# A change to a kernel

A Trainium2 kernel in Tile for eight cores. Each change is traced through the code before it is run; then its result is given, and at the end why.

## The inputs

From the reference program:

~~~python
D_MODEL = 1024
BATCH = 1
SEQ = 512
DEPTH = 2
N_META = 16
DN_HEADS = 4
DN_DK = 128
DN_DV = 128
DN_KEY = DN_HEADS * DN_DK
DN_VAL = DN_HEADS * DN_DV
CONV_W = 4
CHUNK = 64
SA_HEADS = 8
SA_DH = 64
SA_W = SA_HEADS * SA_DH
IDX_HEADS = 8
IDX_DH = 64
K_MAX = 256
Q_BLOCK = 128
ROPE_THETA = 10000.0
MIX_W = DN_VAL + SA_W
N_GROUPS = 4
EXP_PER_GROUP = 8
N_EXPERTS = N_GROUPS * EXP_PER_GROUP
TOP_K_IN_GROUP = 2
D_EXPERT = 256
DEEPNORM_ALPHA = (2.0 * DEPTH) ** 0.25
DEEPNORM_BETA = (8.0 * DEPTH) ** -0.25
SPLIT_SIZES = (DN_KEY, DN_KEY, DN_VAL, DN_VAL, DN_HEADS, DN_HEADS,
               SA_W, SA_W, SA_W, IDX_HEADS * IDX_DH, IDX_DH, IDX_HEADS)
SPLIT_POINTS = tuple(int(s) for s in np.cumsum(SPLIT_SIZES)[:-1])
D_IN_PROJ = int(sum(SPLIT_SIZES))
VALUE_COLS = (2, 8)
kernel_name = 'hybrid_deltanet_dsa_hmoe'
F32 = jnp.float32
_drawn_inputs = setup_float32
def setup_float32(seed: int = 0) -> dict:
    key = jax.random.key(0)
    ks = jax.random.split(key, 20)
    nrm = lambda k, shape, s: jax.random.normal(k, shape, F32) * s
    d_sc = D_MODEL ** -0.5
    col_scale = np.concatenate([np.full((s,), DEEPNORM_BETA if i in VALUE_COLS else 1.0, np.float32)
                                for i, s in enumerate(SPLIT_SIZES)])
    dt = jnp.exp(jax.random.uniform(ks[5], (DEPTH, DN_HEADS), F32, math.log(1e-3), math.log(1e-1)))
    return {
        'x': nrm(ks[0], (BATCH, SEQ, D_MODEL), 1.0),
        'meta_tokens': nrm(ks[1], (N_META, D_MODEL), 1.0),
        'w_in': nrm(ks[2], (DEPTH, D_MODEL, D_IN_PROJ), d_sc) * jnp.asarray(col_scale),
        'conv_w': nrm(ks[3], (DEPTH, CONV_W, 2 * DN_KEY + DN_VAL), CONV_W ** -0.5),
        'a_log': jnp.log(jax.random.uniform(ks[4], (DEPTH, DN_HEADS), F32, 1.0, 16.0)),
        'dt_bias': dt + jnp.log(-jnp.expm1(-dt)),
        'dn_norm_g': 1.0 + nrm(ks[6], (DEPTH, DN_DV), 0.02),
        'w_out': nrm(ks[7], (DEPTH, MIX_W, D_MODEL), MIX_W ** -0.5 * DEEPNORM_BETA),
        'ln1_g': 1.0 + nrm(ks[8], (DEPTH, D_MODEL), 0.02),
        'ln1_b': nrm(ks[9], (DEPTH, D_MODEL), 0.02),
        'w_grp': nrm(ks[10], (DEPTH, D_MODEL, N_GROUPS), d_sc),
        'b_grp': nrm(ks[11], (DEPTH, N_GROUPS), 0.01),
        'w_rtr': nrm(ks[12], (DEPTH, D_MODEL, N_EXPERTS), d_sc),
        'b_rtr': nrm(ks[13], (DEPTH, N_EXPERTS), 0.01),
        'w1': nrm(ks[14], (DEPTH, N_EXPERTS, D_MODEL, D_EXPERT), d_sc),
        'w3': nrm(ks[15], (DEPTH, N_EXPERTS, D_MODEL, D_EXPERT), d_sc),
        'w2': nrm(ks[16], (DEPTH, N_EXPERTS, D_EXPERT, D_MODEL), D_EXPERT ** -0.5 * DEEPNORM_BETA),
        'ln2_g': 1.0 + nrm(ks[17], (DEPTH, D_MODEL), 0.02),
        'ln2_b': nrm(ks[18], (DEPTH, D_MODEL), 0.02),
    }
def setup_float32(seed=0):
    import zlib
    import numpy as np
    out = dict(_drawn_inputs(seed))
    spreads = {}
    factors = {'dn_norm_g': 8.0, 'b_grp': 5.812, 'b_rtr': 6.286}
    for name, (base, spread) in spreads.items():
        noise = np.random.default_rng([zlib.crc32(name.encode()), seed]).standard_normal(out[name].shape)
        drawn = base * np.exp(spread * noise) if base else spread * noise
        out[name] = __import__('jax').numpy.asarray(drawn.astype(out[name].dtype))
    for name, factor in factors.items():
        out[name] = (out[name] * factor).astype(out[name].dtype)
    return out
def setup_inputs():
    return {k: jnp.asarray(v).astype(jnp.bfloat16) for k, v in setup_float32(0).items()}
~~~

## The kernel

This version passes the check below. Parts that the changes do not touch are left out, as marked.

~~~python
import numpy as np
import ml_dtypes
import concourse.bass as bass
from concourse import mybir
DBG = False
F32, F16, BF = mybir.dt.float32, mybir.dt.float16, mybir.dt.bfloat16
ACT = mybir.ActivationFunctionType
ALU = mybir.AluOpType
AX = mybir.AxisListType
L = 2
NT = 528
ALPHA = float((2.0 * L) ** 0.25)
NEG = -1e30
GROUPS = [list(range(8))]
OFF = 0
def input_shard_spec():
    e = ("core_a", "core_b", "hbm")
    return {
        "meta_tokens": (e, None),
        "w1": (None, e, None, None),
        "w3": (None, e, None, None),
        "w2": (None, e, None, None),
    }
def _tables():
    eye = np.eye(128)
# ... lines 26 to 51 left out
    f16 = np.concatenate([eye, perm, shift, hsum.reshape(128, 256), mk.reshape(128, 512), mkT.reshape(128, 512), cos, sin, np.tile(np.arange(64) - 1000 - OFF, (128, 1))], 1).astype(np.float16)
    triu = (r <= c).astype(np.float32)
    swap = np.zeros((128, 128), np.float32)
    swap[i, (i + 64) % 128] = 1.0
    f32 = np.concatenate([triu, triu, np.ones((128, 128)), swap, np.full((128, 10), -0.5)], 1).astype(np.float32)
    dm = np.concatenate([np.where(c > r, 0, NEG), np.where(c >= r, 0, NEG)], 1)
    cm = np.where(c <= r, 0, NEG)
    b16 = np.concatenate([eye, dm, cm], 1).astype(ml_dtypes.bfloat16)
# ... lines 60 to 74 left out
def kernel(tc, ins, outs):
    nc = tc.nc
    V, A, G, T, S = nc.vector, nc.scalar, nc.gpsimd, nc.tensor, nc.sync
# ... lines 78 to 80 left out
    def dbg(name, ap):
        if DBG:
            d = nc.dram_tensor("dbg_" + name, list(ap.shape), ap.dtype)
            G.dma_start(d[tuple(slice(None) for _ in ap.shape)], ap)
    from contextlib import ExitStack
    with ExitStack() as ctx:
        cst = ctx.enter_context(tc.sbuf_pool(name="cst", bufs=1))
# ... lines 88 to 90 left out
        s2 = ctx.enter_context(tc.sbuf_pool(name="s2", bufs=2))
        psA = ctx.enter_context(tc.psum_pool(name="psA", bufs=4))
        psm = ctx.enter_context(tc.psum_pool(name="psm", bufs=4))
        def sa(dt=F32):
            return psA.tile([128, 512 if dt == F32 else 1024], dt, tag="sa", name="sat")
        def sm(dt=F32):
            return psm.tile([128, 512 if dt == F32 else 1024], dt, tag="sm", name="smt")
        def after(a_, b_, sync=True):
            c = mybir.DependencyClass.Sync if sync else mybir.DependencyClass.NoSync
            tc.add_manual_dep(a_.ins, b_.ins.name, mybir.DependencyInfo(c, mybir.DependencyReason.DATA), reason="order")
        h = sb.tile([66, 1024], F32, name="h_own", tag="h", bufs=2)
        xn16 = sb.tile([66, 1024], F16, name="xn16", tag="xn16")
        hb = sb.tile([66, 1024], BF, name="hb", tag="h", bufs=2)
# ... lines 104 to 106 left out
        b16c = cst.tile([128, 512], BF, name="b16c")
        identb, dmask, cmask = b16c[:, 0:128], b16c[:, 128:384], b16c[:, 384:512]
        A.dma_start(identb, b16t[:, 0:128])
        A.dma_start(hb[64:66, :], ins["meta_tokens"][:, :])
        wi = wp.tile([128, 8, 584], BF, name="wi")
        S.dma_start(wi[:], ins["w_in"][0].rearrange("(p k) c -> p k c", k=8)[:, :, 3592:4176])
        hTo = s2.tile([128, 8, 66], F16, name="hTo")
# ... lines 114 to 118 left out
        c16 = cst.tile([128, 130], F16, name="c16")
        after(S.dma_start(c16[:], c16t[bass.ds(pid, 1)].rearrange("s p d -> (s p) d")), first)
        f16c = cst.tile([128, 3 * 128 + 256 + 1024 + 2 * NT + 64], F16, name="f16c")
        S.dma_start(f16c[:], f16t[:, :])
        ident, perm, shift = f16c[:, 0:128], f16c[:, 128:256], f16c[:, 256:384]
# ... lines 124 to 127 left out
        f32c = cst.tile([128, 522], F32, name="f32c")
        S.dma_start(f32c[:], f32t[:, :])
        triu2, triu, ones, swap, mhalf = f32c[:, 0:256], f32c[:, 0:128], f32c[:, 256:384], f32c[:, 384:512], f32c[:, 512:522]
        S.dma_start(b16c[:, 128:512], b16t[:, 128:512])
        coso, sino, selba = c16[:, 0:64], c16[:, 64:128], c16[:, 128:130]
        caus = cst.tile([128, 272], BF, name="caus")
        S.dma_start(caus[:], cbft[bass.ds(pid, 1)].rearrange("s p d -> (s p) d"))
        def load_small(l):
            cw = wp.tile([128, 3, 4], BF, name="cw")
# ... lines 137 to 139 left out
            with nc.allow_non_contiguous_dma(reason="small"):
# ... lines 141 to 143 left out
                hp = wp.tile([128, 4], BF, name="hp")
# ... lines 145 to 147 left out
                gb = wp.tile([128, 4, 8], BF, name="gb", bufs=2)
# ... lines 149 to 151 left out
        def load_win(l):
            wa = wp.tile([128, 8, 712], BF, name="wa")
# ... lines 154 to 156 left out
            else:
                wi_ = wp.tile([128, 8, 584], BF, name="wi")
# ... lines 159 to 162 left out
            def ld(eng, c0, n, src):
                eng.dma_start(wa[:, :, c0:c0 + n], wv[:, :, src])
# ... lines 165 to 172 left out
            cwf = wp.tile([128, 12], F32, name="cwf")
            V.tensor_copy(cwf[:], cw[:].rearrange("p a t -> p (a t)"))
            dg = wp.tile([128, 4, 384], F16, name="dg")
# ... lines 176 to 178 left out
            hpf = wp.tile([128, 4], F32, name="hpf")
            V.tensor_copy(hpf[:, 1:3], hp[:, 1:3])
            A.activation(hpf[:, 0:1], hp[:, 0:1], ACT.Exp)
            gbf = wp.tile([128, 4, 8], F32, name="gbf", bufs=2)
            V.tensor_copy(gbf[:], gb[:])
            return wa, wi_, dg, hpf, gbf
        def load_wo(l, dep=None):
            wo = wp.tile([128, 8, 1024], BF, name="wo")
# ... lines 187 to 190 left out
            wr = wp.tile([128, 8, 36], BF, name="wr")
            S.dma_start(wr[:, :, 0:4], ins["w_grp"][l].rearrange("(p k) c -> p k c", k=8))
            S.dma_start(wr[:, :, 4:36], ins["w_rtr"][l].rearrange("(p k) c -> p k c", k=8))
            br = wp.tile([1, 36], BF, name="br")
# ... lines 195 to 197 left out
        def load_moe(l, dep, free=0):
            w1 = wm.tile([128, 4, 8, 256], BF, name="w1")
            w3 = wm.tile([128, 4, 8, 256], BF, name="w3")
            w2 = wm.tile([128, 4, 2, 1024], BF, name="w2")
            for e in range(4):
                ds_ = [S.dma_start(w1[:, e], ins["w1"][l, e].rearrange("(p k) c -> p k c", k=8)),
                       S.dma_start(w3[:, e], ins["w3"][l, e].rearrange("(p k) c -> p k c", k=8)),
                       S.dma_start(w2[:, e], ins["w2"][l, e].rearrange("(f p) c -> p f c", p=128))]
                if e >= free:
                    for d in ds_:
                        after(d, dep)
            return w1, w3, w2
        def transpose_h(src, idn, dt):
            psv = sm(dt)[:, 0:1024].rearrange("p (k t) -> p k t", t=128)
            hv = src[:].rearrange("t (p k) -> t k p", k=8)
            for k in range(8):
                T.transpose(psv[:, k, 0:66], hv[:, k, :], idn[0:66, 0:66])
            return psv[:, :, 0:66]
        def bcast(hTo):
            hT = sb.tile([128, 8, 8, 66], F16, name="hT", tag="hT")
            with tc.collective(replica_groups=GROUPS, shared_outs=[hT[:]], sems=1) as cc:
                inc = cc.remote_dma_broadcast_einops(hT[:], hTo[:], remote_sem=cc.sems[0], repeat="R p k t -> S p R k t")
                trig = cc.last_trigger
                cc.wait_inc(cc.sems[0], inc, acquire=[hT[:]])
            return hT, trig
        xg = [sb.tile([128, 3 + NT], F16, name=f"xg{k}") for k in range(3)]
        for t in xg:
            V.memset(t[:, 0:3], 0.0)
        bd = sb.tile([128, 4, 128], F16, name="bd")
        V.memset(bd[:], 0.0)
        g5 = sb.tile([128, 5], F32, name="g5")
        Mv = sb.tile([128, 129], F32, name="Mv")
        V.memset(Mv[:, 0:1], 3e38)
        Mw = sb.tile([128, 129], F32, name="Mw")
        V.memset(Mw[:, 0:1], 3e38)
        snd32 = sb.tile([128, 5, 33], F32, name="snd")
        V.memset(snd32[:], 0.0)
        snd = snd32[:].bitcast(F16)
        sndS = sb.tile([128, 5, 64], F16, name="sndS")
        V.memset(sndS[:], 0.0)
        z5 = sb.tile([128, 5, 16], F32, name="z5")
        V.memset(z5[:], 0.0)
        cg = sb.tile([128, 5, 4], F32, name="cg")
        V.memset(cg[:], 0.0)
        lim = sb.tile([1, 8], F32, name="lim")
        for k in range(8):
            V.memset(lim[:, k:k + 1], 64.0 * (k + 1) - OFF)
        one16 = sb.tile([1, 66], F16, name="one16")
        V.memset(one16[:], 1.0)
        TN = [(0, 16)] + [(16 + 128 * j, 128) for j in range(4)]
        hT, htrig = bcast(hTo)
        nxt = load_win(0)
        for l in range(L):
            wa, wi, dg, hpf, gbf = nxt
            def proj(r, c0, m, al):
                pv = al()[:, 0:264].rearrange("p (R t) -> p R t", t=66)
                for k in range(8):
                    T.matmul(pv[0:m], wa[:, k, c0:c0 + m], hT[:, 4 * r:4 * r + 4, k, :], start=(k == 0), stop=(k == 7))
                return pv
            def evac(r, dst, pv, m, cp):
                x = dst[0:m, 16:NT].rearrange("p (j R t) -> p j R t", j=4, R=8)[:, :, 4 * r:4 * r + 4, :]
                cp(x, pv[0:m, :, 0:64].rearrange("p R (j t) -> p j R t", j=4))
                cp(dst[0:m, 8 * r:8 * r + 8].rearrange("p (R t) -> p R t", R=4), pv[0:m, :, 64:66])
            def pq(g, r):
                evac(r, xg[g][:, 3:3 + NT], proj(r, g * 128, 128, sm), 128, A.copy)
# ... lines 263 to 266 left out
            ik = s1.tile([128, NT], F16, name="ik", tag="x16", bufs=3)
# ... lines 268 to 273 left out
            iq = s1.tile([128, 256], F16, name="iq")
# ... lines 275 to 280 left out
            w4 = s1.tile([128, 4], F32, name="w4")
            V.tensor_copy(w4[0:64, :], pw[0:64, 0:8].rearrange("p (a b) -> p a b", b=2)[:, :, 0])
            V.tensor_copy(w4[64:128, :], pw[64:128, 0:8].rearrange("p (a b) -> p a b", b=2)[:, :, 1])
            x5 = s1.tile([128, NT], F16, name="x5", tag="x16", bufs=3)
            pq(0, 0)
            hsw = s1.tile([128, 4, 2, 128], F16, name="hsw")
            for p in range(4):
                V.tensor_scalar(hsw[:, p], hsum, w4[:, p:p + 1], None, op0=ALU.mult)
            def rope(x16, n, c, s, out, bc=1, e1=V):
                t1 = s2.tile([128, NT], F16, name="rt1", bufs=1)
                t2 = s2.tile([128, NT], F16, name="rt2", bufs=1)
                hf = n if bc > 1 else n // 2
                e1.tensor_tensor(t1[:, 0:n].rearrange("p (a b) -> p a b", a=bc), x16[:, 0:n].rearrange("p (a b) -> p a b", a=bc), c, op=ALU.mult)
                for r in range(n // hf):
                    ps = sa()
                    T.matmul(ps[:, 0:hf], perm, x16[:, r * hf:(r + 1) * hf], start=True, stop=True)
                    V.tensor_tensor(t2[:, r * hf:(r + 1) * hf].rearrange("p (a b) -> p a b", a=bc), ps[:, 0:hf].rearrange("p (a b) -> p a b", a=bc), s if bc > 1 else s[:, :, r * hf:(r + 1) * hf], op=ALU.mult)
                V.tensor_tensor(out, t1[:, 0:n], t2[:, 0:n], op=ALU.add)
            kir = s1.tile([128, NT], F16, name="kir")
            rope(ik, NT, cos.unsqueeze(1), sin.unsqueeze(1), kir[:])
            pq(0, 1)
            qir = s1.tile([128, 256], F16, name="qir")
# ... lines 303 to 307 left out
            rw = s1.tile([128, 4, NT], F16, name="rw", tag="mT")
# ... lines 309 to 322 left out
            sc = s1.tile([128, 272], F32, name="sc")
# ... lines 324 to 329 left out
            for i, (t0, n) in enumerate(TN):
                T.matmul(pba[0:n, 2 * i:2 * i + 2], x5[64:72, t0:t0 + n], selba[64:72, :], start=True, stop=True, tile_position=(64, 0))
            ba = s1.tile([128, 5, 2], F32, name="ba")
            V.tensor_copy(ba[:], pba[:, 0:10].rearrange("p (a b) -> p a b", b=2))
            sp = s1.tile([128, 8, 5], F32, name="sp")
            ax = ba[:, :, 1]
            after(A.activation(sp[:, 0], ax, ACT.Abs, bias=hpf[:, 1:2]), pre, sync=False)
            A.activation(sp[:, 1], sp[:, 0], ACT.Exp, scale=-1.0)
            lastln = A.activation(sp[:, 2], sp[:, 1], ACT.Ln, bias=1.0)
            after(A.activation(sp[:, 5], ba[:, :, 0], ACT.Exp, scale=-1.0), pre, sync=False)
            V.tensor_scalar(sp[:, 3], ax, hpf[:, 1:2], 0.0, op0=ALU.add, op1=ALU.max)
            V.tensor_tensor(sp[:, 4], sp[:, 3], sp[:, 2], op=ALU.add)
            V.memset(g5[:], 0.0)
            V.tensor_scalar(g5[:, 1:5], sp[:, 4, 1:5], hpf[:, 0:1], -1.0, op0=ALU.mult, op1=ALU.mult)
            V.tensor_scalar(g5[0:16, 0:1], sp[0:16, 4, 0:1], hpf[0:16, 0:1], -1.0, op0=ALU.mult, op1=ALU.mult)
            wk = [s1.tile([128, 272], F32, name=f"wk{k}") for k in range(2)]
# ... lines 346 to 352 left out
            sil = s1.tile([128, 5, 384], F16, name="sil")
            ss = s1.tile([128, 5, 2], F32, name="ss")
            V.memset(ss[:], 1.0)
            rs = s1.tile([128, 5, 6], F32, name="rs")
            for i, (t0, n) in enumerate(TN):
                ps = sm()
                for g in range(3):
                    for t in range(4):
                        T.matmul(ps[0:n, g * 128:(g + 1) * 128], xg[g][:, t0 + t:t0 + t + n], dg[:, t, g * 128:(g + 1) * 128], start=(t == 0), stop=(t == 3))
                th = s2.tile([128, 384], F32, name="th")
                lt = A.activation(th[0:n], ps[0:n, 0:384], ACT.Tanh, scale=0.5)
                V.scalar_tensor_tensor(sil[0:n, i], th[0:n], 1.0, ps[0:n, 0:384], op0=ALU.add, op1=ALU.mult)
                jk = s2.tile([128, 128], F16, name="jk")
                for g in range(2):
                    A.activation(jk[0:n], sil[0:n, i, g * 128:(g + 1) * 128], ACT.Square, accum_out=ss[0:n, i, g:g + 1])
                after(lt, lastln, sync=False)
            pg = sa()
            T.matmul(pg[:, 0:5], triu, g5[:], start=True, stop=True)
            T.matmul(pg[:, 8:13], ones, g5[:], start=True, stop=True)
            gc = s1.tile([128, 6, 5], F32, name="gc")
            V.tensor_copy(gc[:, 0], pg[:, 0:5])
            V.tensor_copy(gc[:, 5], pg[:, 8:13])
            V.tensor_scalar(gc[:, 1], gc[:, 0], -1.0, None, op0=ALU.mult)
            V.tensor_scalar(sp[:, 5], sp[:, 5], 1.0, None, op0=ALU.add)
            V.reciprocal(sp[:, 6], sp[:, 5])
            V.tensor_scalar(sp[:, 7], sp[:, 6], 0.5, None, op0=ALU.mult)
            A.activation(gc[:, 2], gc[:, 0], ACT.Exp)
            A.activation(gc[:, 3], gc[:, 5], ACT.Exp)
            V.tensor_tensor(gc[:, 5], gc[:, 5], gc[:, 0], op=ALU.subtract)
            ml = s1.tile([128, 5, 4], F32, name="ml")
            V.memset(ml[:, :, 0], 1.0)
            V.tensor_copy(ml[:, :, 1], sp[:, 6])
            V.tensor_tensor(ml[:, :, 2], sp[:, 6], gc[:, 2], op=ALU.mult)
            A.activation(ml[:, :, 3], gc[:, 5], ACT.Exp)
            pre2 = A.preload_act_table_set("natural_log_exp_and_others")
            after(pre2, lt, sync=False)
            V.tensor_scalar(ss[:], ss[:], 4e-6, None, op0=ALU.add)
            after(A.activation(ss[:], ss[:], ACT.Ln), pre2, sync=False)
            A.activation(ss[:], ss[:], ACT.Exp, scale=-0.5)
            V.tensor_tensor(rs[:, :, 0:4], ml[:], ss[:, :, 1:2].to_broadcast([128, 5, 4]), op=ALU.mult)
            lastrs = V.tensor_scalar(rs[:, :, 4:5], ss[:, :, 0:1], float(128 ** -0.5), None, op0=ALU.mult)
            DT = s1.tile([128, 5, 128], F32, name="DT")
            for i, (t0, n) in enumerate(TN):
                gb = s2.tile([128, 128], F32, name="gb")
                V.tensor_scalar(gb[0:n, 0:n], ones[0:n, 0:n], g5[0:n, i:i + 1], None, op0=ALU.mult)
                pd = sm()
                T.matmul(pd[0:n, 0:n], gb[0:n, 0:n], triu[0:n, 0:n], start=True, stop=False)
                T.matmul(pd[0:n, 0:n], identb[0:n, 0:n], dmask[0:n, 128:128 + n], start=False, stop=True)
                A.activation(DT[0:n, i, 0:n], pd[0:n, 0:n], ACT.Exp, bias=gc[0:n, 1, i:i + 1])
            x4 = s1.tile([128, NT], F16, name="x4", tag="x16", bufs=3)
            for r in range(2):
                evac(r, x4, proj(r, 384, 128, sa), 128, A.copy)
            xr = s1.tile([128, NT], F16, name="xr")
            rope(x4, NT, cos.unsqueeze(1), sin.unsqueeze(1), xr[:], e1=G)
            kT = s1.tile([64, NT], F16, name="kT")
# ... lines 408 to 414 left out
            v16 = s1.tile([128, 5, 64], F16, name="v16")
            A.copy(v16[0:16, 0, :], pvt[0:16, 0:64])
            A.copy(v16[:, 1:5, :], pvt[:, 64:320].rearrange("p (a b) -> p a b", a=4))
            cnt = [0]
            def ev(dst, src, mul=None):
                cnt[0] += 1
                if cnt[0] % 2:
                    if mul is None:
                        A.copy(dst, src)
                    else:
                        A.mul(dst, src, mul)
                elif mul is None:
                    V.tensor_copy(dst, src)
                else:
                    V.tensor_scalar(dst, src, mul, None, op0=ALU.mult)
            tT = s1.tile([128, 5, 3, 128], F16, name="tT")
            NA = s1.tile([128, 5, 2, 128], F16, name="NA")
            C = s1.tile([128, 5, 5, 128], F16, name="C")
            X0 = s1.tile([128, 5, 2, 128], F16, name="X0")
            kbg = s1.tile([128, 5, 128], F16, name="kbg")
            vb = s1.tile([128, 5, 64], F16, name="vb")
            for i in (1, 2, 3, 4, 0):
                n = TN[i][1]
                dgn = s2.tile([128, 2, 128], F16, name="dgn")
                V.tensor_scalar(dgn[0:n, 0, 0:n], ident[0:n, 0:n], rs[0:n, i, 1:2], None, op0=ALU.mult)
                A.mul(dgn[0:n, 1, 0:n], ident[0:n, 0:n], rs[0:n, i, 4:5])
                pt = sm()
                ptv = pt[:].rearrange("p (a b) -> p a b", a=4)
                T.matmul(ptv[:, 0, 0:n], sil[0:n, i, 128:256], ident[0:n, 0:n], start=True, stop=True)
                T.matmul(ptv[:, 1, 0:n], sil[0:n, i, 128:256], dgn[0:n, 0, 0:n], start=True, stop=True)
                T.matmul(ptv[:, 2, 0:n], sil[0:n, i, 0:128], dgn[0:n, 1, 0:n], start=True, stop=True)
                ev(tT[:, i, :, 0:n], ptv[:, 0:3, 0:n])
            for i in (1, 2, 3, 4, 0):
                n = TN[i][1]
                pk = sm()
                pkv = pk[:, 0:256].rearrange("p (a b) -> p a b", a=2)
                T.matmul(pkv[0:n, :, 0:n], tT[:, i, 0, 0:n], tT[:, i, 1:3, 0:n], start=True, stop=True)
                V.scalar_tensor_tensor(NA[0:n, i, :, 0:n], pkv[0:n, :, 0:n], rs[0:n, i, 0:1], DT[0:n, i, 0:n].unsqueeze(1).to_broadcast([n, 2, n]), op0=ALU.mult, op1=ALU.mult)
                pn = sm(F16)
                T.transpose(pn[0:n, 0:n], NA[0:n, i, 0, 0:n], ident[0:n, 0:n])
                nm = 4 if n == 128 else 1
# ... lines 456 to 458 left out
            for i in (1, 2, 3, 4, 0):
                n = TN[i][1]
                G.tensor_scalar(vb[0:n, i], sil[0:n, i, 256:320], sp[0:n, 7, i:i + 1], None, op0=ALU.mult)
                G.tensor_scalar(kbg[0:n, i], sil[0:n, i, 128:256], rs[0:n, i, 2:3], None, op0=ALU.mult)
# ... lines 463 to 465 left out
            thr = s1.tile([128, 2], F32, name="thr")
            mm = s1.tile([128, 129], F32, name="mm")
# ... lines 468 to 470 left out
            mrow = s1.tile([128, 272], BF, name="mrow")
            V.tensor_scalar(mrow[:], sc[:], thr[:, 1:2], NEG, op0=ALU.is_lt, op1=ALU.mult)
            Mk = s1.tile([128, 4, NT], BF, name="Mk", tag="mT")
# ... lines 474 to 484 left out
            P2 = s1.tile([128, 5, 2, 128], F16, name="P2")
# ... lines 486 to 495 left out
            for r in (1, 2):
                R_ = s1.tile([128, 5, 4, 128], F16, name=f"R{r}")
# ... lines 498 to 512 left out
            R3 = s1.tile([128, 5, 2, 128], F16, name="R3", tag="P2")
# ... lines 514 to 531 left out
            for m_ in range(1, 4):
                Y = s1.tile([128, 4, 128], F16, name="Y", tag="X0")
# ... lines 534 to 539 left out
                Xn = s1.tile([128, 5, 2, 128], F16, name="Xn", tag="R1" if m_ % 2 else "R2")
# ... lines 541 to 562 left out
            nwT = s1.tile([128, 4, 128], F16, name="nwT")
# ... lines 564 to 568 left out
            S32 = s1.tile([128, 64], F32, name="S32")
            S16 = s1.tile([128, 64], F16, name="S16")
            for i, (t0, n) in enumerate(TN):
# ... lines 572 to 575 left out
                vn = s2.tile([128, 2, 64], F16, name="vn")
                if i < 4:
                    V.tensor_scalar(vn[0:n, 1], pu[0:n, 0:64], rs[0:n, i, 3:4], None, op0=ALU.mult)
                A.copy(vn[0:n, 0], pu[0:n, 0:64])
                if i < 4:
                    pS = sm()
# ... lines 582 to 584 left out
                if i > 0:
                    T.matmul(po[0:n, 64:128], tT[:, i, 2, 0:n], S16[:], start=True, stop=True)
                if i < 4:
# ... lines 588 to 590 left out
                    else:
                        S32n = s2.tile([128, 64], F32, name="S32n")
                        S16 = s2.tile([128, 64], F16, name="S16n")
                        V.scalar_tensor_tensor(S16[:], S32[:], gc[:, 3, i:i + 1], pS[:, 0:64], op0=ALU.mult, op1=ALU.add)
                        if i < 3:
                            V.scalar_tensor_tensor(S32n[:], S32[:], gc[:, 3, i:i + 1], pS[:, 0:64], op0=ALU.mult, op1=ALU.add)
                        S32 = S32n
                ssf = snd32[:, :, 32:33]
                osb = s2.tile([128, 64], F32, name="osb")
                if i > 0:
                    A.copy(osb[0:n], po[0:n, 0:64])
                    V.scalar_tensor_tensor(osb[0:n], po[0:n, 64:128], gc[0:n, 2, i:i + 1], osb[0:n], op0=ALU.mult, op1=ALU.add)
                else:
                    V.tensor_copy(osb[0:n], po[0:n, 0:64])
                jk = s2.tile([128, 128], F16, name="jk")
                A.activation(jk[0:n, 0:64], osb[0:n], ACT.Square, accum_out=ssf[0:n, i, :])
                V.scalar_tensor_tensor(snd[0:n, i, 0:64], osb[0:n], 0.5, sil[0:n, i, 320:384], op0=ALU.mult, op1=ALU.mult)
            for i in (0, 4, 3, 2, 1):
                t0, n = TN[i]
                W = t0 + n
# ... lines 611 to 620 left out
                mx = s2.tile([128, 4], F32, name="mx")
# ... lines 622 to 625 left out
                pe = s2.tile([128, NT], F16, name="pe")
                sms = s2.tile([128, 4], F32, name="sms")
# ... lines 628 to 633 left out
                peT = s2.tile([128, 5, 128], F16, name="peT")
# ... lines 635 to 653 left out
            lnp = s1.tile([66, 4, 1024], BF, name="lnp")
            for k, nm in enumerate(("ln1_g", "ln1_b", "ln2_g", "ln2_b")):
                S.dma_start(lnp[:, k, :], ins[nm][l].partition_broadcast(66))
            wrg = s1.tile([128, 8, 36], F16, name="wrg")
            V.tensor_tensor(wrg[:], wr[:], gbf[:, 0, :].unsqueeze(2).to_broadcast([128, 8, 36]), op=ALU.mult)
            b16f = s1.tile([128, 8], F16, name="b16f")
# ... lines 660 to 663 left out
            brg = s1.tile([1, 36], F16, name="brg")
            V.tensor_tensor(brg[:], pbr[0:1, 0:36], br[:], op=ALU.add)
            rc32 = s1.tile([66, 8, 33], F32, name="rc")
            rc = rc32[:].bitcast(F16)
            rcS = s1.tile([66, 8, 64], F16, name="rcS")
# ... lines 669 to 675 left out
            m16 = s1.tile([66, 512], F16, name="m16")
            st = sb.tile([66, 16], F32, name="st")
# ... lines 678 to 683 left out
            mxT = s1.tile([128, 8, 66], F16, name="mxT")
# ... lines 685 to 697 left out
            def layernorm(hold, addp):
                x = s1.tile([66, 1024], F32, name="lnx")
                bs = s2.tile([66, 2, 6], F32, name="bs")
                for q in range(2):
                    cs = slice(q * 512, (q + 1) * 512)
                    V.scalar_tensor_tensor(x[:, cs], hold[:, cs], ALPHA, addp[q], op0=ALU.mult, op1=ALU.add)
                    V.bn_stats(bs[:, q, :], x[:, cs])
                mv = s2.tile([66, 5], F32, name="mv")
                V.bn_aggr(mv[:, 0:2], bs[:].rearrange("p a b -> p (a b)"))
                V.tensor_scalar(mv[:, 2:3], mv[:, 1:2], 1e-5, None, op0=ALU.add)
                G.tensor_tensor(mv[:, 3:4], mv[:, 2:3], mhalf[0:66, 0:1], op=ALU.pow)
                return x, mv
            def normalise(x, mv):
                V.tensor_scalar(mv[:, 4:5], mv[:, 0:1], mv[:, 3:4], -1.0, op0=ALU.mult, op1=ALU.mult)
                V.tensor_scalar(xn16[:, 0:512], x[:, 0:512], mv[:, 0:1], mv[:, 3:4], op0=ALU.subtract, op1=ALU.mult)
                return A.activation(xn16[:, 512:1024], x[:, 512:1024], ACT.Identity, scale=mv[:, 3:4], bias=mv[:, 4:5])
            def affine(x, mv, gk, out, dep=None):
                f_ = V.scalar_tensor_tensor(x[:], x[:], mv[:, 0:1], lnp[:, gk, :], op0=ALU.subtract, op1=ALU.mult)
                if dep is not None:
                    after(f_, dep, sync=False)
                V.scalar_tensor_tensor(out[:], x[:], mv[:, 3:4], lnp[:, gk + 1, :], op0=ALU.mult, op1=ALU.add)
            x_, mv_ = layernorm(h, [t[0:66] for t in pmm])
            normalise(x_, mv_)
            hTo = s2.tile([128, 8, 66], F16, name="hTo")
            V.tensor_copy(hTo[:], transpose_h(xn16, ident, F16))
            hall = s1.tile([128, 5, 1024], F16, name="hall", tag="hall")
            y = s1.tile([128, 5, 1024], F16, name="y", tag="y")
            with tc.collective(replica_groups=GROUPS, shared_outs=[hall[:], cg[:]], sems=2) as cc:
# ... lines 726 to 731 left out
                lg = sb.tile([66, 36], F32, name="lg")
                V.tensor_copy(lg[:], prt[0:66, 0:36])
                rt = sb.tile([66, 32], F32, name="rt")
# ... lines 735 to 738 left out
                el = sb.tile([66, 4, 8], F32, name="el")
# ... lines 740 to 743 left out
                ex = sb.tile([66, 32], F32, name="ex")
                A.activation(ex[:], elf, ACT.Exp, bias=rt[:, 12:13])
                cb = sb.tile([66, 2, 32], F32, name="cb")
# ... lines 747 to 754 left out
            h1 = sb.tile([66, 1024], F32, name="h1", tag="h", bufs=2)
# ... lines 756 to 759 left out
            TK = [128] * 4 + [16]
            m5 = s1.tile([128, 5, 4], F32, name="m5")
# ... lines 762 to 765 left out
            cg16 = s1.tile([128, 5, 4], F16, name="cg16")
# ... lines 767 to 769 left out
            mc = s1.tile([128, 6, 4], F32, name="mc")
# ... lines 771 to 776 left out
            r2 = s1.tile([128, 5, 4], F16, name="r2")
            V.scalar_tensor_tensor(r2[:], m5[:], -1001.0, prv[:, 0:5, :], op0=ALU.mult, op1=ALU.add)
            nx = s1.tile([1, 16], F32, name="nx")
            nxi = s1.tile([1, 2], mybir.dt.int32, name="nxi")
# ... lines 781 to 785 left out
            def moe_pass(first):
                Sel = s1.tile([128, 5, 4, 64], F16, name="Sel", tag="Sel")
                for j, n in enumerate(TK):
                    V.tensor_tensor(Sel[0:n, j], r2[0:n, j, :].unsqueeze(2).to_broadcast([n, 4, 64]), iota[0:n].unsqueeze(1).to_broadcast([n, 4, 64]), op=ALU.is_equal)
                xgT = s1.tile([128, 8, 256], F16, name="xgT", tag="xgT")
# ... lines 791 to 802 left out
                pw = psm.tile([128, 512], F32, tag="sm", name="smt")
# ... lines 804 to 806 left out
                wsl = s1.tile([128, 2], F32, name="wsl", tag="wsl")
                V.tensor_copy(wsl[0:64, :], pw[0:64, 0:12:6])
                V.tensor_copy(wsl[64:128, :], pw[64:128, 1:13:6])
                SelT = s1.tile([128, 2, NT], F16, name="SelT", tag="SelT")
# ... lines 811 to 819 left out
                hid = s1.tile([128, 4, 2, 64], F16, name="hid", tag="hid")
                yg = s1.tile([128, 2, 1024], F16, name="yg", tag="yg")
                for pr_ in range(2):
# ... lines 823 to 830 left out
                    th2 = s1.tile([128, 256], F32, name="th2", tag="th2", bufs=2)
                    A.activation(th2[:], ph_[:, 0:256], ACT.Tanh, scale=0.5)
                    t3 = s1.tile([128, 256], F32, name="t3", tag="t3", bufs=2)
                    V.scalar_tensor_tensor(t3[:], th2[:], 1.0, ph_[:, 0:256], op0=ALU.add, op1=ALU.mult)
                    V.scalar_tensor_tensor(hid[:, 2 * pr_:2 * pr_ + 2].rearrange("p a b c -> p (a b c)"), t3[:], 0.5, ph_[:, 256:512], op0=ALU.mult, op1=ALU.mult)
# ... lines 836 to 861 left out
            ys = s1.tile([66, 1024], F16, name="ys")
# ... lines 863 to 869 left out
            if l == 0:
                lastA = normalise(x_, mv_)
                hTo = s2.tile([128, 8, 66], F16, name="hTo")
                pv = transpose_h(xn16, ident, F16)
                ht_ = s2.tile([128, 8, 66], F16, name="ht_", bufs=1)
# ... lines 875 to 877 left out
                h2 = sb.tile([66, 1024], F32, name="h2", tag="h", bufs=2)
# ... lines 879 to 881 left out
            else:
                ho = sb.tile([66, 1024], BF, name="ho")
                affine(x_, mv_, 2, ho)
                fin = s1.tile([64, 8, 1024], BF, name="fin", tag="hall")
# ... lines 886 to 893 left out
~~~

## The check

Each version is built for the chip and then run in the instruction-level simulator with its race detector on. The run must end, and the outputs must be finite and agree with the reference within bounds. A version can fail by a data race, a semaphore race, a deadlock, NaN or inf, wrong values, a read of memory that it has not written, or a refusal by the build. The simulator fills memory that was never written with NaN and refuses most reads of bytes that still belong to an earlier tile. Tile gives a tile its slot at its first write; tiles of one tag take their slots in the order in which the code first writes them, while other ready work may be reordered; a deadlock over slots is found when the kernel is built.

## Change 1, to the kernel above

~~~diff
--- before.py
+++ after.py
@@ -53,7 +53,7 @@
     triu = (r <= c).astype(np.float32)
     swap = np.zeros((128, 128), np.float32)
     swap[i, (i + 64) % 128] = 1.0
-    f32 = np.concatenate([triu, triu, np.ones((128, 128)), swap, np.full((128, 10), -0.5)], 1).astype(np.float32)
+    f32 = np.concatenate([triu, triu, np.ones((128, 128)), swap, np.full((128, 10), -0.5), eye], 1).astype(np.float32)
     dm = np.concatenate([np.where(c > r, 0, NEG), np.where(c >= r, 0, NEG)], 1)
     cm = np.where(c <= r, 0, NEG)
     b16 = np.concatenate([eye, dm, cm], 1).astype(ml_dtypes.bfloat16)
@@ -125,9 +125,10 @@
         mk = f16c[:, 640:1152].rearrange("p (a m) -> p a m", a=4)
         mkT = f16c[:, 1152:1664].rearrange("p (a m) -> p a m", a=4)
         cos, sin, iota = f16c[:, 1664:1664 + NT], f16c[:, 1664 + NT:1664 + 2 * NT], f16c[:, 1664 + 2 * NT:1728 + 2 * NT]
-        f32c = cst.tile([128, 522], F32, name="f32c")
+        f32c = cst.tile([128, 650], F32, name="f32c")
         S.dma_start(f32c[:], f32t[:, :])
         triu2, triu, ones, swap, mhalf = f32c[:, 0:256], f32c[:, 0:128], f32c[:, 256:384], f32c[:, 384:512], f32c[:, 512:522]
+        id32 = f32c[:, 522:650]
         S.dma_start(b16c[:, 128:512], b16t[:, 128:512])
         coso, sino, selba = c16[:, 0:64], c16[:, 64:128], c16[:, 128:130]
         caus = cst.tile([128, 272], BF, name="caus")
@@ -329,19 +330,20 @@
             V.tensor_copy(pba[:, 0:10], z5[:].rearrange("p a b -> p (a b)")[:, 0:10])
             for i, (t0, n) in enumerate(TN):
                 T.matmul(pba[0:n, 2 * i:2 * i + 2], x5[64:72, t0:t0 + n], selba[64:72, :], start=True, stop=True, tile_position=(64, 0))
-            ba = s1.tile([128, 5, 2], F32, name="ba")
-            V.tensor_copy(ba[:], pba[:, 0:10].rearrange("p (a b) -> p a b", b=2))
-            sp = s1.tile([128, 8, 5], F32, name="sp")
-            ax = ba[:, :, 1]
-            after(A.activation(sp[:, 0], ax, ACT.Abs, bias=hpf[:, 1:2]), pre, sync=False)
+            un = s1.tile([128, 2, 5], F32, name="un")
+            pbv = pba[:, 0:10].rearrange("p (a b) -> p b a", b=2)
+            V.tensor_scalar(un[:, 0], pbv[:, 1], hpf[:, 1:2], None, op0=ALU.add)
+            V.tensor_scalar(un[:, 1], pbv[:, 0], -1.0, None, op0=ALU.mult)
+            sp = s1.tile([128, 4, 2, 5], F32, name="sp")
+            after(A.activation(sp[:, 0], un[:], ACT.Abs), pre, sync=False)
             A.activation(sp[:, 1], sp[:, 0], ACT.Exp, scale=-1.0)
-            lastln = A.activation(sp[:, 2], sp[:, 1], ACT.Ln, bias=1.0)
-            after(A.activation(sp[:, 5], ba[:, :, 0], ACT.Exp, scale=-1.0), pre, sync=False)
-            V.tensor_scalar(sp[:, 3], ax, hpf[:, 1:2], 0.0, op0=ALU.add, op1=ALU.max)
-            V.tensor_tensor(sp[:, 4], sp[:, 3], sp[:, 2], op=ALU.add)
+            A.activation(sp[:, 2], sp[:, 1], ACT.Ln, bias=1.0)
+            V.scalar_tensor_tensor(sp[:, 3], un[:], 0.0, sp[:, 2], op0=ALU.max, op1=ALU.add)
+            beta = s1.tile([128, 5], F32, name="beta")
+            lastln = A.activation(beta[:], sp[:, 3, 1], ACT.Exp, scale=-1.0)
             V.memset(g5[:], 0.0)
-            V.tensor_scalar(g5[:, 1:5], sp[:, 4, 1:5], hpf[:, 0:1], -1.0, op0=ALU.mult, op1=ALU.mult)
-            V.tensor_scalar(g5[0:16, 0:1], sp[0:16, 4, 0:1], hpf[0:16, 0:1], -1.0, op0=ALU.mult, op1=ALU.mult)
+            V.tensor_scalar(g5[:, 1:5], sp[:, 3, 0, 1:5], hpf[:, 0:1], -1.0, op0=ALU.mult, op1=ALU.mult)
+            V.tensor_scalar(g5[0:16, 0:1], sp[0:16, 3, 0, 0:1], hpf[0:16, 0:1], -1.0, op0=ALU.mult, op1=ALU.mult)
             wk = [s1.tile([128, 272], F32, name=f"wk{k}") for k in range(2)]
             cur = sc
             for r in range(16):
@@ -353,52 +355,46 @@
             sil = s1.tile([128, 5, 384], F16, name="sil")
             ss = s1.tile([128, 5, 2], F32, name="ss")
             V.memset(ss[:], 1.0)
-            rs = s1.tile([128, 5, 6], F32, name="rs")
             for i, (t0, n) in enumerate(TN):
                 ps = sm()
                 for g in range(3):
                     for t in range(4):
                         T.matmul(ps[0:n, g * 128:(g + 1) * 128], xg[g][:, t0 + t:t0 + t + n], dg[:, t, g * 128:(g + 1) * 128], start=(t == 0), stop=(t == 3))
-                th = s2.tile([128, 384], F32, name="th")
-                lt = A.activation(th[0:n], ps[0:n, 0:384], ACT.Tanh, scale=0.5)
-                V.scalar_tensor_tensor(sil[0:n, i], th[0:n], 1.0, ps[0:n, 0:384], op0=ALU.add, op1=ALU.mult)
+                lt = A.activation(sil[0:n, i], ps[0:n, 0:384], ACT.Silu)
+                after(lt, lastln, sync=False)
                 jk = s2.tile([128, 128], F16, name="jk")
-                for g in range(2):
-                    A.activation(jk[0:n], sil[0:n, i, g * 128:(g + 1) * 128], ACT.Square, accum_out=ss[0:n, i, g:g + 1])
-                after(lt, lastln, sync=False)
+                A.activation(jk[0:n], sil[0:n, i, 0:128], ACT.Square, accum_out=ss[0:n, i, 0:1])
+                jv = s2.tile([128, 128], F16, name="jv")
+                V.scalar_tensor_tensor(jv[0:n], sil[0:n, i, 128:256], 1.0, sil[0:n, i, 128:256], op0=ALU.mult, op1=ALU.mult, accum_out=ss[0:n, i, 1:2])
             pg = sa()
             T.matmul(pg[:, 0:5], triu, g5[:], start=True, stop=True)
             T.matmul(pg[:, 8:13], ones, g5[:], start=True, stop=True)
-            gc = s1.tile([128, 6, 5], F32, name="gc")
-            V.tensor_copy(gc[:, 0], pg[:, 0:5])
-            V.tensor_copy(gc[:, 5], pg[:, 8:13])
-            V.tensor_scalar(gc[:, 1], gc[:, 0], -1.0, None, op0=ALU.mult)
-            V.tensor_scalar(sp[:, 5], sp[:, 5], 1.0, None, op0=ALU.add)
-            V.reciprocal(sp[:, 6], sp[:, 5])
-            V.tensor_scalar(sp[:, 7], sp[:, 6], 0.5, None, op0=ALU.mult)
-            A.activation(gc[:, 2], gc[:, 0], ACT.Exp)
-            A.activation(gc[:, 3], gc[:, 5], ACT.Exp)
-            V.tensor_tensor(gc[:, 5], gc[:, 5], gc[:, 0], op=ALU.subtract)
-            ml = s1.tile([128, 5, 4], F32, name="ml")
-            V.memset(ml[:, :, 0], 1.0)
-            V.tensor_copy(ml[:, :, 1], sp[:, 6])
-            V.tensor_tensor(ml[:, :, 2], sp[:, 6], gc[:, 2], op=ALU.mult)
-            A.activation(ml[:, :, 3], gc[:, 5], ACT.Exp)
+            pgs = s1.tile([128, 16], F32, name="pgs")
+            V.tensor_copy(pgs[:].rearrange("p (a b) -> p a b", a=2)[:, :, 0:5], pg[:, 0:16].rearrange("p (a b) -> p a b", a=2)[:, :, 0:5])
+            gc, gl = pgs[:, 0:5], pgs[:, 8:13]
             pre2 = A.preload_act_table_set("natural_log_exp_and_others")
             after(pre2, lt, sync=False)
-            V.tensor_scalar(ss[:], ss[:], 4e-6, None, op0=ALU.add)
+            V.tensor_scalar(ss[:], ss[:], 1e-6, None, op0=ALU.add)
             after(A.activation(ss[:], ss[:], ACT.Ln), pre2, sync=False)
-            A.activation(ss[:], ss[:], ACT.Exp, scale=-0.5)
-            V.tensor_tensor(rs[:, :, 0:4], ml[:], ss[:, :, 1:2].to_broadcast([128, 5, 4]), op=ALU.mult)
-            lastrs = V.tensor_scalar(rs[:, :, 4:5], ss[:, :, 0:1], float(128 ** -0.5), None, op0=ALU.mult)
-            DT = s1.tile([128, 5, 128], F32, name="DT")
+            lh = s1.tile([128, 3, 5], F32, name="lh")
+            V.tensor_scalar(lh[:, 0:2], ss[:].rearrange("p a b -> p b a"), -0.5, None, op0=ALU.mult)
+            es = s1.tile([128, 4, 5], F32, name="es")
+            V.scalar_tensor_tensor(es[:, 1], lh[:, 0], float(-0.5 * np.log(128.0)), gc, op0=ALU.add, op1=ALU.add)
+            V.tensor_tensor(es[:, 0], lh[:, 1], sp[:, 3, 1], op=ALU.subtract)
+            V.tensor_tensor(es[:, 0], es[:, 0], gc, op=ALU.add)
+            V.tensor_tensor(lh[:, 2], lh[:, 1], gc, op=ALU.subtract)
+            V.tensor_tensor(es[:, 2], lh[:, 2], gl, op=ALU.add)
+            V.tensor_copy(es[:, 3], gl)
+            rs = s1.tile([128, 4, 5], F32, name="rs")
+            A.activation(rs[:], es[:], ACT.Exp)
+            DT = s1.tile([128, 5, 2, 128], F32, name="DT")
             for i, (t0, n) in enumerate(TN):
-                gb = s2.tile([128, 128], F32, name="gb")
-                V.tensor_scalar(gb[0:n, 0:n], ones[0:n, 0:n], g5[0:n, i:i + 1], None, op0=ALU.mult)
                 pd = sm()
-                T.matmul(pd[0:n, 0:n], gb[0:n, 0:n], triu[0:n, 0:n], start=True, stop=False)
-                T.matmul(pd[0:n, 0:n], identb[0:n, 0:n], dmask[0:n, 128:128 + n], start=False, stop=True)
-                A.activation(DT[0:n, i, 0:n], pd[0:n, 0:n], ACT.Exp, bias=gc[0:n, 1, i:i + 1])
+                pdv = pd[:, 0:256].rearrange("p (a b) -> p a b", a=2)
+                T.matmul(pdv[0:n, :, 0:n], identb[0:n, 0:n], dmask[0:n].rearrange("p (a b) -> p a b", a=2)[:, :, 0:n], start=True, stop=False, skip_group_check=True)
+                for q in range(2):
+                    T.matmul(pdv[0:n, q, 0:n], es[0:n, q, i:i + 1].to_broadcast([n, n]), id32[0:n, 0:n], start=False, stop=(q == 1), skip_group_check=True)
+                A.activation(DT[0:n, i, :, 0:n], pdv[0:n, :, 0:n], ACT.Exp, bias=lh[0:n, 2, i:i + 1])
             x4 = s1.tile([128, NT], F16, name="x4", tag="x16", bufs=3)
             for r in range(2):
                 evac(r, x4, proj(r, 384, 128, sa), 128, A.copy)
@@ -427,7 +423,7 @@
                     V.tensor_copy(dst, src)
                 else:
                     V.tensor_scalar(dst, src, mul, None, op0=ALU.mult)
-            tT = s1.tile([128, 5, 3, 128], F16, name="tT")
+            tT = s1.tile([128, 5, 2, 128], F16, name="tT")
             NA = s1.tile([128, 5, 2, 128], F16, name="NA")
             C = s1.tile([128, 5, 5, 128], F16, name="C")
             X0 = s1.tile([128, 5, 2, 128], F16, name="X0")
@@ -435,21 +431,16 @@
             vb = s1.tile([128, 5, 64], F16, name="vb")
             for i in (1, 2, 3, 4, 0):
                 n = TN[i][1]
-                dgn = s2.tile([128, 2, 128], F16, name="dgn")
-                V.tensor_scalar(dgn[0:n, 0, 0:n], ident[0:n, 0:n], rs[0:n, i, 1:2], None, op0=ALU.mult)
-                A.mul(dgn[0:n, 1, 0:n], ident[0:n, 0:n], rs[0:n, i, 4:5])
-                pt = sm()
-                ptv = pt[:].rearrange("p (a b) -> p a b", a=4)
-                T.matmul(ptv[:, 0, 0:n], sil[0:n, i, 128:256], ident[0:n, 0:n], start=True, stop=True)
-                T.matmul(ptv[:, 1, 0:n], sil[0:n, i, 128:256], dgn[0:n, 0, 0:n], start=True, stop=True)
-                T.matmul(ptv[:, 2, 0:n], sil[0:n, i, 0:128], dgn[0:n, 1, 0:n], start=True, stop=True)
-                ev(tT[:, i, :, 0:n], ptv[:, 0:3, 0:n])
+                ptv = sm(F16)[:, 0:256].rearrange("p (a b) -> p a b", a=2)
+                T.transpose(ptv[:, 0, 0:n], sil[0:n, i, 128:256], ident[0:n, 0:n])
+                T.transpose(ptv[:, 1, 0:n], sil[0:n, i, 0:128], ident[0:n, 0:n])
+                ev(tT[:, i, :, 0:n], ptv[:, :, 0:n])
             for i in (1, 2, 3, 4, 0):
                 n = TN[i][1]
                 pk = sm()
                 pkv = pk[:, 0:256].rearrange("p (a b) -> p a b", a=2)
-                T.matmul(pkv[0:n, :, 0:n], tT[:, i, 0, 0:n], tT[:, i, 1:3, 0:n], start=True, stop=True)
-                V.scalar_tensor_tensor(NA[0:n, i, :, 0:n], pkv[0:n, :, 0:n], rs[0:n, i, 0:1], DT[0:n, i, 0:n].unsqueeze(1).to_broadcast([n, 2, n]), op0=ALU.mult, op1=ALU.mult)
+                T.matmul(pkv[0:n, :, 0:n], tT[:, i, 0, 0:n], tT[:, i, :, 0:n], start=True, stop=True)
+                V.tensor_tensor(NA[0:n, i, :, 0:n], pkv[0:n, :, 0:n], DT[0:n, i, :, 0:n], op=ALU.mult)
                 pn = sm(F16)
                 T.transpose(pn[0:n, 0:n], NA[0:n, i, 0, 0:n], ident[0:n, 0:n])
                 nm = 4 if n == 128 else 1
@@ -458,8 +449,8 @@
                 G.tensor_tensor(X0[0:n, i, :, 0:n], C[0:n, i, 0:2, 0:n], ident[0:n, 0:n].unsqueeze(1).to_broadcast([n, 2, n]), op=ALU.add)
             for i in (1, 2, 3, 4, 0):
                 n = TN[i][1]
-                G.tensor_scalar(vb[0:n, i], sil[0:n, i, 256:320], sp[0:n, 7, i:i + 1], None, op0=ALU.mult)
-                G.tensor_scalar(kbg[0:n, i], sil[0:n, i, 128:256], rs[0:n, i, 2:3], None, op0=ALU.mult)
+                G.tensor_scalar(vb[0:n, i], sil[0:n, i, 256:320], beta[0:n, i:i + 1], None, op0=ALU.mult)
+                G.tensor_scalar(kbg[0:n, i], sil[0:n, i, 128:256], rs[0:n, 0, i:i + 1], None, op0=ALU.mult)
             psw = sa()
             T.matmul(psw[:, 0:128], swap, Mv[:, 1:129], start=True, stop=True)
             V.tensor_copy(Mw[:, 1:129], psw[:, 0:128])
@@ -575,7 +566,7 @@
                     T.matmul(pu[0:n, 0:64], nwT[:, i - 1], S16[:], start=False, stop=True)
                 vn = s2.tile([128, 2, 64], F16, name="vn")
                 if i < 4:
-                    V.tensor_scalar(vn[0:n, 1], pu[0:n, 0:64], rs[0:n, i, 3:4], None, op0=ALU.mult)
+                    V.tensor_scalar(vn[0:n, 1], pu[0:n, 0:64], rs[0:n, 2, i:i + 1], None, op0=ALU.mult)
                 A.copy(vn[0:n, 0], pu[0:n, 0:64])
                 if i < 4:
                     pS = sm()
@@ -583,7 +574,7 @@
                 po = sm()
                 T.matmul(po[0:n, 0:64], NA[0:n, i, 1, 0:n], vn[0:n, 0], start=True, stop=True)
                 if i > 0:
-                    T.matmul(po[0:n, 64:128], tT[:, i, 2, 0:n], S16[:], start=True, stop=True)
+                    T.matmul(po[0:n, 64:128], tT[:, i, 1, 0:n], S16[:], start=True, stop=True)
                 if i < 4:
                     if i == 0:
                         V.tensor_copy(S16[:], pS[:, 0:64])
@@ -591,20 +582,20 @@
                     else:
                         S32n = s2.tile([128, 64], F32, name="S32n")
                         S16 = s2.tile([128, 64], F16, name="S16n")
-                        V.scalar_tensor_tensor(S16[:], S32[:], gc[:, 3, i:i + 1], pS[:, 0:64], op0=ALU.mult, op1=ALU.add)
+                        V.scalar_tensor_tensor(S16[:], S32[:], rs[:, 3, i:i + 1], pS[:, 0:64], op0=ALU.mult, op1=ALU.add)
                         if i < 3:
-                            V.scalar_tensor_tensor(S32n[:], S32[:], gc[:, 3, i:i + 1], pS[:, 0:64], op0=ALU.mult, op1=ALU.add)
+                            V.scalar_tensor_tensor(S32n[:], S32[:], rs[:, 3, i:i + 1], pS[:, 0:64], op0=ALU.mult, op1=ALU.add)
                         S32 = S32n
                 ssf = snd32[:, :, 32:33]
                 osb = s2.tile([128, 64], F32, name="osb")
                 if i > 0:
                     A.copy(osb[0:n], po[0:n, 0:64])
-                    V.scalar_tensor_tensor(osb[0:n], po[0:n, 64:128], gc[0:n, 2, i:i + 1], osb[0:n], op0=ALU.mult, op1=ALU.add)
+                    V.scalar_tensor_tensor(osb[0:n], po[0:n, 64:128], rs[0:n, 1, i:i + 1], osb[0:n], op0=ALU.mult, op1=ALU.add)
                 else:
                     V.tensor_copy(osb[0:n], po[0:n, 0:64])
                 jk = s2.tile([128, 128], F16, name="jk")
                 A.activation(jk[0:n, 0:64], osb[0:n], ACT.Square, accum_out=ssf[0:n, i, :])
-                V.scalar_tensor_tensor(snd[0:n, i, 0:64], osb[0:n], 0.5, sil[0:n, i, 320:384], op0=ALU.mult, op1=ALU.mult)
+                V.tensor_tensor(snd[0:n, i, 0:64], osb[0:n], sil[0:n, i, 320:384], op=ALU.mult)
             for i in (0, 4, 3, 2, 1):
                 t0, n = TN[i]
                 W = t0 + n
@@ -829,10 +820,8 @@
                                 for k in range(8):
                                     T.matmul(phv[:, wi_, e2, f, :], w_[:, e, k, f * 128:(f + 1) * 128], xgT[:, k, e * 64:(e + 1) * 64], start=(k == 0), stop=(k == 7))
                     th2 = s1.tile([128, 256], F32, name="th2", tag="th2", bufs=2)
-                    A.activation(th2[:], ph_[:, 0:256], ACT.Tanh, scale=0.5)
-                    t3 = s1.tile([128, 256], F32, name="t3", tag="t3", bufs=2)
-                    V.scalar_tensor_tensor(t3[:], th2[:], 1.0, ph_[:, 0:256], op0=ALU.add, op1=ALU.mult)
-                    V.scalar_tensor_tensor(hid[:, 2 * pr_:2 * pr_ + 2].rearrange("p a b c -> p (a b c)"), t3[:], 0.5, ph_[:, 256:512], op0=ALU.mult, op1=ALU.mult)
+                    A.activation(th2[:], ph_[:, 0:256], ACT.Silu)
+                    V.tensor_tensor(hid[:, 2 * pr_:2 * pr_ + 2].rearrange("p a b c -> p (a b c)"), th2[:], ph_[:, 256:512], op=ALU.mult)
                 for pr_ in range(2):
                     py = [sa(), sa()]
                     for q in range(2):
~~~

### Trace

1. Hunks in order.
 - `_tables`: `f32` gains `eye` (columns 522:650).
 - Constants: `f32c` goes from 522 to 650 columns, and `id32` is a new view.
 - Gates: `ba` and the old `sp` give way to `un` [128,2,5], `sp` [128,4,2,5] and `beta` [128,5]. `lastln` moves to the last Exp.
 - Conv: Tanh plus a Vector product becomes ACT `Silu`. The k-square sum moves to Vector with `accum_out`, through a new `jv`.
 - Norms and decay: `gc`, `ml` and the old `rs` give way to `pgs`, `lh`, `es` and `rs` [128,4,5].
 - `DT` becomes [128,5,2,128]. `pd` holds a bf16 mask and two fp32 matmuls.
 - `tT` drops from three to two slots, now made by transposes in an F16 `sm` bank.
 - `NA`, `vb`, `kbg`, `vn`, the state, `osb` and `snd` take new scale operands.
 - MoE: `Silu`, with `t3` removed.

2. Table. The widths 128+128+128+128+10 give 522, and `eye` brings 650, equal to the tile. `id32` starts at byte 2088, a multiple of 4. The DMA `f32c[:]` from `f32t[:, :]` writes it before use. The declaration of `f32t` is in a left-out part; nothing printed fixes it at 522.

3. Gates. `pba` columns 0:10 are zeroed from `z5`, then written per token tile at 2i, 2i+1. `pbv = ... "p (a b) -> p b a"` makes `pbv[:, 1]` columns 1,3,5,7,9, the old `ba[:, :, 1]`, and `pbv[:, 0]` the old `ba[:, :, 0]`. Both readers are Vector with one PSUM tensor input, which is allowed. `un` = (a+dt_bias, -b). `sp[:,2]` = ln(1+exp(-|u|)), and `max(u,0)+sp[:,2]` is softplus(u). `beta` = exp(-softplus(-b)) = sigmoid(b), the old `sp[:, 6]`. `g5` reads `sp[:, 3, 0, 1:5]` and `sp[0:16, 3, 0, 0:1]`, the old `sp[:, 4]`. All partitions are finite because of the zeros in `pba`.

4. Can the new `lastln` close a cycle? It needs the Vector `sp[:,3]`, which needs only earlier ACT work. `after(lt, lastln)` makes every Silu follow it. A conv `ps` may sit in an `sm` slot meanwhile, but nothing in the gate chain as printed asks for a later `sm` slot; its `pba` is written before the loop. `pre2` follows the last `lt`, and Ln follows `pre2`. No edge points backwards.

5. Silu factor. Old `sil` = (tanh(x/2)+1)·x = 2·silu(x); the new one is silu(x).
 - The eps: |2k|²+4e-6 = 4(|k|²+1e-6), so `1e-6` matches.
 - `vb` had 0.5·beta and now has beta.
 - `snd` had 0.5 and now has none.
 - k and q are normalised, so the factor cancels there.
 - MoE: old t3·0.5 is silu, and the new product is `th2` times the PSUM half, one PSUM input.
 The Trainium skill lists Silu among the activation functions, so the operation itself is available. Every printed consumer of `sil` agrees with the new scale.

6. `accum_out` on `scalar_tensor_tensor`. It computes (k·1.0)·k into `jv` and accumulates to fp32 `ss[0:n,i,1:2]`. Is the reduction a sum? The Trainium skill mentions accumulator outputs of Vector operations but not the reduction for this one. No line contradicts a sum, and the low-precision concern does not apply, since `ss` is F32. This stays a residual doubt. Rows 16 and up of tile 0 keep the memset 1.0.

7. `pgs`. The read `pg[:, 0:16]` as (2,8), cut to 0:5, touches columns 0:5 and 8:13, exactly the two matmul outputs. Columns 5:8 and 13:16 of `pgs` stay unwritten, and the `gc` and `gl` slices never read them. The second `start=True` in that bank clears bits, not data, and nothing accumulates afterwards.

8. Logs. `ss` becomes ln(norm²). `lh[:,0]` = ln rq, `lh[:,1]` = ln rk, `lh[:,2]` = ln rk - gc.
 - `es0` = ln rk + ln beta + gc.
 - `es1` = ln rq - 0.5·ln128 + gc.
 - `es2` = ln rk - gc + gl.
 - `es3` = gl.
 All four rows are written before `A.activation(rs[:], es[:], ACT.Exp)`. Against the old factors: `kbg` used beta·exp(gc)·rk = rs0; `vn[1]` used rk·exp(gl-gc) = rs2; the state used exp(gl) = rs3; the q·S term used rq·128^-0.5 in `tT` times exp(gc) = rs1, and `tT[:, i, 1]` is now raw q. All four match. No exponent blows up: g is negative, so gl-gc ≤ 0, and `lh[:,2]` with positive -gc is used only as a bias.

9. `DT`. The first matmul writes columns (q, 0:n): identb.T @ dmask gives the mask. Half 0 is c>r, half 1 is c>=r. Next, lhsT is `es[k]` repeated over m and rhs is the identity, so result[m,n] = es_q[n]. The bias adds ln rk[m] - gc[m]. So DT[m,0,n] = rk[m]·rk[n]·beta[n]·exp(gc[n]-gc[m]), and DT[m,1,n] is the same with the q factor. Old `NA` was raw k·scaled operand·`rs[...,0]`·DT: equal, save that half 0 now has a zero diagonal. That half feeds the strictly triangular solve: `X0` adds the identity to masked `C`. The mask product lies in lines left out, but a delta-rule A with unit diagonal needs a zero diagonal, so the stricter mask agrees.

10. PSUM bits for `pd`. The mask matmul has `start=True`, so first_mm clears the bank's bits over the written quadrants and sets those of all 2n columns. The q=0 and q=1 matmuls have `start=False` and find set bits, so both add, in line with the Trainium skill's accumulation rule. There is no second `start` to clear them. For n=16 the shapes are K=16, M=16, N=16, at partitions 0:16. The stop flag has no hardware effect, and `skip_group_check=True` is given. Width 256 fits one bank. Mask -1e30 plus a small number stays finite, and Exp gives 0. Is the zero-step lhsT legal? Partition dim 0 steps a row, and later dims are element steps on the partition, so step 0 is expressible. fp32 operands match each other within each matmul.

11. Transposes. `ptv` is an F16 view of one `sm` bank, [128,2,128]. `T.transpose(ptv[:, 0, 0:n], sil[0:n, i, 128:256], ident[0:n, 0:n])` gives [128,n]. n is 128 or 16, even and unit step, so the paired 2-byte writes land properly. The second transpose clears bits only, and neither accumulates. `ev` reads the written columns alone. `pk` uses slot 0 as lhsT and slots 0:2 as rhs: k·k and k·q, the old order. `NA` then takes one PSUM and one SBUF input.

12. Removed names. `ba`, `ml`, `dgn`, `th`, `t3`, `lastrs` and Vector's `mhalf`-free reciprocal path have no printed later reader. Left-out lines could still name `gc[:, k, ...]` or `tT[:, i, 2]`, but none of the printed readers does. Space: `DT` +2560, `f32c` +512, `jv` +512 bytes, against `th` -3072, `t3` -2048, `tT` -1280, `gb` -1024 and `dgn` -1024. The total shrinks.

13. Weighing. Algebra, initialisation, PSUM bits and ordering close. The riskiest new access is the three-matmul accumulation in `pd`, closed by the single `start=True` mask matmul that covers both halves. The remaining doubt is the Vector `accum_out` form, with nothing against it. The forecast is that the version passes.

Verdict before the run: it passes the check (chance of passing: 77 in 100).

### Result

The version passed the check.

## Why change 1 passed

A near version read memory that it had not written, or went out of bounds:

~~~text
concourse.bass_interp.WorkerFailure: Worker process crashed during simulation: 1 (exit code 1), 2 (exit code 1), 3 (exit code 1), 4 (exit code 1), 5 (exit code 1), 6 (exit code 1), 7 (exit code 1), 8 (exit code 1)
Worker 1 raised RuntimeError: Attempt to read data for psum tensor sat_618 (id: 32) accessed memory that's potentially conflicting with
- sat_412 (line 95, id: 20)
(The other workers' errors are in this exception's `raised`, and on stderr.)
~~~

From that version to this one:

~~~diff
--- before.py
+++ after.py
@@ -371,5 +371,5 @@
             T.matmul(pg[:, 8:13], ones, g5[:], start=True, stop=True)
             pgs = s1.tile([128, 16], F32, name="pgs")
-            V.tensor_copy(pgs[:], pg[:, 0:16])
+            V.tensor_copy(pgs[:].rearrange("p (a b) -> p a b", a=2)[:, :, 0:5], pg[:, 0:16].rearrange("p (a b) -> p a b", a=2)[:, :, 0:5])
             gc, gl = pgs[:, 0:5], pgs[:, 8:13]
             pre2 = A.preload_act_table_set("natural_log_exp_and_others")
~~~

The tile `pg = sa()` is written in two pieces: `T.matmul(pg[:, 0:5], triu, ...)` and `T.matmul(pg[:, 8:13], ones, ...)`. Columns 5:8 and 13:16 of `pg` get no write. The easiest place to break was therefore the single evacuation that replaces the two old copies.

The near version used `V.tensor_copy(pgs[:], pg[:, 0:16])`, which reads those six gap columns too. It failed with a read of "psum tensor sat_618" that is "potentially conflicting with" `sat_412`. Both names come from `sa()`, whose pool has four slots, so the bytes in the gaps still belonged to an earlier tile. The message does not print `pg`, but that copy is the only line that differs, `pg` is the only PSUM tile that it reads, and with the line changed the version passes, so `sat_618` is `pg`.

The passing line views both sides as two groups of eight and cuts `[:, :, 0:5]`. It reads columns 0:5 and 8:13, exactly what the matmuls wrote. The later views `gc, gl = pgs[:, 0:5], pgs[:, 8:13]` stay inside the copied columns.

The rule, from the check as stated, is that most reads of bytes that still belong to an earlier tile are refused, whether or not the value is used. In the near version nothing printed uses the gap columns of `pgs`, so on a chip that read would likely be harmless (not run).

The trace in hindsight. The forecast was right. Step 7 decided it: it matched the strided copy to the two matmul outputs and kept `gc` and `gl` off the gaps. Step 13 named `pd` as the riskiest access; the near failure was at `pg`.

Step 4 is false at "needs only earlier ACT work": `sp[:, 3]` also reads `un`, which Vector writes from `pba`; still no cycle.

Step 8 is false at "used only as a bias": `lh[:, 2]` also feeds `V.tensor_tensor(es[:, 2], lh[:, 2], gl, op=ALU.add)`, with the sum still as the step gives it.

Step 10 is false at "N=16" for the mask matmul: it writes `pdv[0:n, :, 0:n]`, which is 32 columns for n=16. Only the two fp32 matmuls have N=16, and the step's conclusion stands.

Step 9's diagonal argument rested on left-out lines. The pass settles for the simulator the `accum_out` doubt of step 6, the diagonal and the size of `f32t`.

To carry over. When several copies out of a PSUM tile are merged into one, check that the merged read covers only bytes that have been written through this tile (by its matmuls, or by a fill such as the one of `pba` from `z5`), because gap columns that nobody uses are refused too if they still belong to an earlier tile.
